# A change to a kernel

A Trainium2 kernel in raw Bass. Each change is traced through the code before it is run; then its result is given, and at the end why.

## The inputs

From the reference program:

~~~python
D_MODEL = 1024
BATCH = 1
SEQ = 512
DEPTH = 2
DEC_BATCH = 8
DEC_SEQ = 8
PAST_LEN = 2048
PAGE_SIZE = 128
N_MIXERS = 2
N_ATTN_LAYERS = (DEPTH + 1) // 2
N_GLA_LAYERS = DEPTH // 2
EPS = 1e-6
WINDOW = 128
HEAD_DIM = 64
N_HEADS = D_MODEL // HEAD_DIM
N_KV_HEADS = 4
GROUP = N_HEADS // N_KV_HEADS
Q_DIM = N_HEADS * HEAD_DIM
KV_DIM = N_KV_HEADS * HEAD_DIM
GLA_HEADS = 4
GLA_DK = D_MODEL // 2
GLA_DV = D_MODEL
GLA_DK_HEAD = GLA_DK // GLA_HEADS
GLA_DV_HEAD = GLA_DV // GLA_HEADS
GLA_GATE_RANK = 16
GLA_GATE_NORMALIZER = 16.0
GLA_CHUNK = 64
GLA_IN_DIM = 2 * GLA_DK + 2 * GLA_DV + GLA_GATE_RANK
D_FF = -(-(8 * D_MODEL) // (3 * 256)) * 256
kernel_name = 'swa_gla_hybrid_decode_step'
_drawn_inputs = setup_inputs
def setup_inputs(seed: int = 0) -> dict:
    key = jax.random.key(seed)
    ks = jax.random.split(key, 18)
    f32 = jnp.float32
    nrm = lambda k, shape, scale: jax.random.normal(k, shape, f32) * scale
    return {
        'x_prompt': nrm(ks[0], (BATCH, SEQ, D_MODEL), 1.0),
        'x_sample': nrm(ks[1], (DEC_BATCH, DEC_SEQ, D_MODEL), 1.0),
        'cache_k': nrm(ks[2], (N_ATTN_LAYERS, DEC_BATCH, WINDOW, N_KV_HEADS, HEAD_DIM), 1.0),
        'cache_v': nrm(ks[3], (N_ATTN_LAYERS, DEC_BATCH, WINDOW, N_KV_HEADS, HEAD_DIM), 1.0),
        'state_gla': nrm(ks[4], (N_GLA_LAYERS, DEC_BATCH, GLA_HEADS, GLA_DK_HEAD, GLA_DV_HEAD), 1.0),
        'norm_mix': 1.0 + nrm(ks[5], (DEPTH, D_MODEL), 0.05),
        'norm_ffn': 1.0 + nrm(ks[6], (DEPTH, D_MODEL), 0.05),
        'norm_final': 1.0 + nrm(ks[7], (D_MODEL,), 0.05),
        'w_attn_in': nrm(ks[8], (N_ATTN_LAYERS, D_MODEL, Q_DIM + 2 * KV_DIM), D_MODEL ** -0.5),
        'w_attn_out': nrm(ks[9], (N_ATTN_LAYERS, Q_DIM, D_MODEL), Q_DIM ** -0.5),
        'attn_sinks': nrm(ks[10], (N_ATTN_LAYERS, N_HEADS), 0.5),
        'w_gla_in': nrm(ks[11], (N_GLA_LAYERS, D_MODEL, GLA_IN_DIM), D_MODEL ** -0.5),
        'w_gla_gate_up': nrm(ks[12], (N_GLA_LAYERS, GLA_GATE_RANK, GLA_DK), GLA_GATE_RANK ** -0.5),
        'b_gla_gate': nrm(ks[13], (N_GLA_LAYERS, GLA_DK), 0.1),
        'gla_out_norm': 1.0 + nrm(ks[14], (N_GLA_LAYERS, GLA_DV_HEAD), 0.05),
        'w_gla_out': nrm(ks[15], (N_GLA_LAYERS, GLA_DV, D_MODEL), GLA_DV ** -0.5),
        'w_ffn_in': nrm(ks[16], (DEPTH, D_MODEL, 2 * D_FF), D_MODEL ** -0.5),
        'w_ffn_out': nrm(ks[17], (DEPTH, D_FF, D_MODEL), D_FF ** -0.5),
    }
def setup_inputs(seed=0):
    import zlib
    import numpy as np
    out = dict(_drawn_inputs(seed))
    spreads = {}
    factors = {}
    for name, (base, spread) in spreads.items():
        noise = np.random.default_rng([zlib.crc32(name.encode()), seed]).standard_normal(out[name].shape)
        drawn = base * np.exp(spread * noise) if base else spread * noise
        out[name] = __import__('jax').numpy.asarray(drawn.astype(out[name].dtype))
    for name, factor in factors.items():
        out[name] = (out[name] * factor).astype(out[name].dtype)
    return out
~~~

## The kernel

This version passes the check below. Parts that the changes do not touch are left out, as marked.

~~~python
from contextlib import ExitStack
import numpy as np
import concourse.bass as bass
from concourse import mybir
F32 = mybir.dt.float32
FR = mybir.dt.float32r
BF16 = mybir.dt.bfloat16
U8 = mybir.dt.uint8
WIDTH = {F32: 4, FR: 4, BF16: 2, U8: 1}
ALU = mybir.AluOpType
ACT = mybir.ActivationFunctionType
P = 128
D = 1024
KC = D // P
NP_TOK = 512
NB, NT = 8, 8
NS_TOK = NB * NT
N = NP_TOK + NS_TOK
H = N // 2
NQB = NP_TOK // P
TT = NQB + 1
WIN = 128
HD = 64
NKV, GRP = 4, 4
CTX = WIN + NT
GH, DK, DV = 4, 128, 256
CH = 64
NCH = NP_TOK // CH
FF = 2816
FC = FF // P
RANK = 16
EPS = 1e-6
NEG = -1.0e30
SLOPES = np.exp2(-8.0 * np.arange(1, NKV * GRP + 1, dtype=np.float32) / np.float32(NKV * GRP)).astype(np.float32)
B_V0, B_K, B_Q, B_O0 = 0, 2, 4, 12
B_F1 = [20, 121]
B_F2 = [64, 165]
B_VG, B_GATE, B_VG2, B_HEAD, B_O1 = 88, 92, 93, 97, 113
NBLK = 189
YS = 320
HI_PARTS = [(0, B_F1[0] + 2, True), (B_F1[0] + 2, B_F2[0] + 24, False),
            (B_F2[0] + 24, B_F1[1] + 2, True), (B_F1[1] + 2, NBLK, False)]
STAGE = 4
RING = 2
N_CONST, N_ATTC, N_GLAC = 11, 4, 4
class Tally:
    def __init__(self, sem, keys):
        self.sem = sem
        self.value = {k: i + 1 for i, k in enumerate(keys)}
        self.seen = 0
    def __getitem__(self, key):
        return self.value[key]
    def one(self, *key):
        self.seen += 1
        key = key[0] if len(key) == 1 else key
        assert self.value[key] == self.seen, (key, self.value[key], self.seen)
        return 1
class Chain:
    def __init__(self, eng, sem):
        self.eng, self.sem, self.n = eng, sem, 0
    def link(self, ins):
        self.n += 1
        ins.then_inc(self.sem, 1)
        self.eng.wait_ge(self.sem, self.n)
def tiles_in_order():
    out = [("K", 0), ("K", 1)] + [("Q", n) for n in range(8)] + [("gate", 0), ("q", 0), ("k", 0)]
    for h in range(GH):
        out += head_blocks(h)
    return out
def head_blocks(h):
    return [[("q", 1), ("k", 1), ("r", 0), ("r", 1)], [("q", 2), ("k", 2), ("r", 2), ("r", 3)],
            [("q", 3), ("k", 3), ("r", 4), ("r", 5)], [("r", 6), ("r", 7)]][h]
def gla_tensor_events():
    out = [("z", 0)]
    for h in range(GH):
        out += [("z", h + 1)] if h + 1 < GH else []
        out += [(w, h - 1) for w in ("y0", "y1", "ys")] if h else []
        out += [(w, h) for w in ("at", "ats", "ke", "kes", "u0", "u1", "u2", "u3", "o0", "o1", "os",
                                 "v0", "v1", "v2", "v3")]
    return out + [(w, GH - 1) for w in ("y0", "y1", "ys")]
def gla_vector_events():
    out = [(w, 0) for w in ("z", "la", "scan", "d1", "d2", "q1", "k1", "k2", "q2")]
    for h in range(GH):
        n = h + 1 < GH
        out += ([("yt", h - 1), ("lo", h - 1)] if h else []) + ([("z", h + 1)] if n else [])
        out += [(w, h) for w in ("at", "ats", "qm", "km")] + ([("la", h + 1), ("scan", h + 1)] if n else [])
        out += [("sa", h), ("sb", h)] + ([(w, h + 1) for w in ("d1", "d2", "q1", "k1", "k2")] if n else [])
        out += [(w, h) for w in ("v", "rs", "on")] + ([("q2", h + 1)] if n else [])
    return out + [("yt", GH - 1), ("lo", GH - 1)]
def gla_scalar_events():
    out = [(w, 0) for w in ("abs", "exp", "ln", "e1", "e2", "ek", "dec", "e3")]
    for h in range(GH):
        n = h + 1 < GH
        out += ([("hi", h - 1)] if h else []) + ([(w, h + 1) for w in ("abs", "exp", "ln")] if n else [])
        out += [("ke", h)] + ([(w, h + 1) for w in ("e1", "e2", "ek", "dec")] if n else [])
        out += [(w, h) for w in ("og", "sq", "rt")] + ([("e3", h + 1)] if n else [])
    return out + [("hi", GH - 1)]
def raw(ap):
    return ap.bitcast(F32)
def build(nc, io):
    with ExitStack() as es:
        def sem(name):
            return es.enter_context(nc.semaphore(name))
        arena = es.enter_context(nc.sbuf_tensor("arena", [P, 212800], U8))
        here = [16512]
        def at(name, off, shape, dt=F32):
            return nc.alloc_sbuf_tensor_at(name, shape, dt, offset=off)
        def take(nbytes):
            off = here[0]
            here[0] += (nbytes + 31) // 32 * 32
            return off
        def sb(name, shape, dt=F32):
            return at(name, take(int(np.prod(shape[1:])) * WIDTH[dt]), shape, dt)
        x = sb("x", [P, KC, N])
        xhi = sb("xhi", [P, KC, N], FR)
        xlo = sb("xlo", [P, KC, N], FR)
        wst = sb("wst", [P, STAGE, 1024])
        whi = sb("whi", [P, RING, 1024], FR)
        wlo = sb("wlo", [P, RING, 1024], FR)
# ... lines 120 to 123 left out
        ident = sb("ident", [P, P])
        mean1 = sb("mean1", [P, P])
        gains = sb("gains", [P, 5, KC])
# ... lines 127 to 129 left out
        epsc, zero = epsz[:, 0:1], epsz[:, 1:2]
        sinkp = sb("sinkp", [P, 8, 2])
# ... lines 132 to 153 left out
        QT = at("QT", r1, [P, 8, N])
        KT = at("KT", r1 + 18432, [P, 2, N])
        V = at("V", r1 + 23040, [P, TT, 256])
        OS = at("OS", r1 + 28160, [P, 2, 256])
# ... lines 158 to 163 left out
        SC = at("SC", tail + 8192, [P, 2, 2, 260])
        silr = at("silr", hhi_at, [P, KC, N])
        QK = at("QK", hlo_at, [P, KC, N])
        VG = at("VG", r1, [P, TT, D])
# ... lines 168 to 175 left out
        AT = at("AT", r2 + 9216, [P, TT, P])
        S = at("S", r2 + 11776, [P, NCH, DV])
        qm = at("qm", r2 + 19968, [P, NB, NB, NT])
        km = at("km", r2 + 22016, [NS_TOK, NB, P])
        og = at("og", r2 + 26112, [P, TT, DV])
        rz = at("rz", tail, [P, N])
        S0 = at("S0", tail + 2304, [P, NB, DV])
        cm = at("cm", tail + 10496, [P, 4 * P], U8)
        cms = at("cms", tail + 11008, [NS_TOK, NS_TOK], U8)
        eye8 = at("eye8", tail + 11072, [P, NB, NB])
        scanm = at("scanm", tail + 11328, [P, N], BF16)
        QS = sq
        gd = sq
        junk = acc
        ps = es.enter_context(nc.psum_tensor("ps", [P, 8, 512], F32))
        s_x = [sem("x_loaded0"), sem("x_loaded1")]
        s_const = sem("constants_loaded")
        s_attc = sem("attention_tables_loaded")
        s_glac = sem("gla_tables_loaded")
        s_out = sem("outputs_stored")
        arrived = [sem(f"weights_arrived{i}") for i in range(STAGE)]
        zeroed = sem("zero_written")
        hi_split = sem("weights_hi_split")
        act_split = sem("weights_hi_split_by_scalar")
        w_split = sem("weights_split")
        w_used = sem("blocks_done")
        x_new, sq_done, hi_done = sem("x_updated"), sem("squares_done"), sem("x_hi_done")
        acc_done, lo_done = sem("squares_added"), sem("x_lo_done")
# ... lines 204 to 220 left out
        ga = Tally(sem("gla_scalar"), gla_scalar_events())
        v_read = Tally(sem("v_tiles_read"), [(part, t) for part in range(3) for t in range(TT)])
        block = es.enter_context(nc.Block())
        def pair(b):
            return ps[:, b:b + 2, 0:H]
        def cols(t, c):
            return t[:, c, :].rearrange("p (a n) -> p a n", a=2)
        def halves(t):
            return t[:, :].rearrange("p (a n) -> p a n", a=2)
        @block.sync
        def _(sp):
            w = io["w_blocks"]
            for n in range(STAGE):
                sp.dma_start(wst[:, n, :], w[n]).then_inc(arrived[n], 16)
            def load(n, slot):
                sp.wait_ge(w_split, n - (STAGE - 1))
                sp.dma_start(wst[:, slot, :], w[n]).then_inc(arrived[slot], 16)
            with sp.Fori(1, NBLK // STAGE) as r:
                for slot in range(STAGE):
                    load(r * STAGE + slot, slot)
            for n in range(NBLK // STAGE * STAGE, NBLK):
                load(n, n % STAGE)
            for c in range(KC):
                sp.wait_ge(y_done, c + 1)
                sp.dma_start(io["y"][:, c, :], x[:, c, :]).then_inc(s_y, 16)
            sp.wait_ge(s_y, 16 * KC)
        @block.gpsimd
        def _(pool):
            def split(n, slot, laps, first, own, k):
                if own:
                    pool.wait_ge(arrived[slot], 16 * laps)
                    if not first:
                        pool.wait_ge(w_used, n - (RING - 1))
                    nc.gpsimd.tensor_tensor(whi[:, slot % RING, :], wst[:, slot, :], zero[:, :].broadcast_to([P, 1024]),
                                            ALU.add).then_inc(hi_split, 1)
                pool.wait_ge(hi_split if own else act_split, k)
                nc.gpsimd.tensor_tensor(wlo[:, slot % RING, :], wst[:, slot, :], raw(whi[:, slot % RING, :]),
                                        ALU.subtract).then_inc(w_split, 1)
            nc.gpsimd.memset(zero[:, :], 0.0).then_inc(zeroed, 1)
            pool.wait_ge(zeroed, 1)
            done = {True: 0, False: 0}
            for n0, n1, own in HI_PARTS:
                k0 = done[own] + 1
                laps = (n1 - n0) // STAGE
                head = range(n0, n0 + STAGE) if n0 == 0 else ()
                for n in head:
                    split(n, n % STAGE, 1, n < RING, own, k0 + n - n0)
                m0 = n0 + len(head)
                laps = (n1 - m0) // STAGE
                with pool.Fori(0, laps) as r:
                    for j in range(STAGE):
                        n = m0 + j
                        split(r * STAGE + n, n % STAGE, r + (n // STAGE + 1), False, own, r * STAGE + (k0 + n - n0))
                for n in range(m0 + laps * STAGE, n1):
                    split(n, n % STAGE, n // STAGE + 1, False, own, k0 + n - n0)
                done[own] += n1 - n0
        @block.tensor
        def _(pe):
            mm = nc.tensor.matmul
            def three(out, stat, mov, start, stop):
                mm(out, stat[0], mov[0], start=start, stop=False)
                mm(out, stat[0], mov[1], start=False, stop=False)
                return mm(out, stat[1], mov[0], start=False, stop=stop)
            def feature_block(b, slot, src, c0, nch, first, last, fresh=None, part=None):
                lo, hi = part or (0, nch)
                for c in range(lo, hi):
                    if fresh is not None:
                        pe.wait_ge(lo_done, KC * fresh + c + 1)
                    w = slice(c * P, (c + 1) * P)
                    for a in range(2):
                        s = slice(a * H, (a + 1) * H)
                        ins = three(ps[:, b + a, 0:H], (whi[:, slot, w], wlo[:, slot, w]),
                                    (src[0][:, c0 + c, s], src[1][:, c0 + c, s]),
                                    first and c == 0, last and c == nch - 1)
                return ins
            xs, hs = (xhi, xlo), (hhi, hlo)
            def tile(n, b, src, before=None):
                pe.wait_ge(w_split, n + 1)
                if before is not None:
                    pe.wait_ge(tile_read.sem, tile_read[before])
                feature_block(b, n % RING, src, 0, KC, True, True).then_inc(w_used, 1)
            def norm_sums(k, b, columns):
                pe.wait_ge(acc_done, KC * (k + 1))
                for a in range(2):
                    ins = mm(ps[:, b + a, 0:H], mean1[:, :], acc[:, a * H:(a + 1) * H], start=True, stop=True)
                if columns:
                    for t in range(TT):
                        m = min(P, N - t * P)
                        ins = mm(ps[0:m, 2, 2 * t:2 * t + 2], acc[:, t * P:t * P + m], mean1[:, 0:2],
                                 start=True, stop=True)
                ins.then_inc(norm_mm, 1)
            def v_blocks(n0, nblk, width, fresh=None):
                per = KC // nblk
                for i in range(nblk):
                    n = n0 + i
                    pe.wait_ge(w_split, n + 1)
                    for c in range(per):
                        k = i * per + c
                        if fresh is not None:
                            pe.wait_ge(lo_done, KC * fresh + k + 1)
                        w = slice(c * width, (c + 1) * width)
                        for t in range(TT):
# ... lines 323 to 327 left out
            v_blocks(B_V0, 2, 256, fresh=0)
            pe.wait_ge(s_const, 16 * N_CONST)
            norm_sums(0, 0, True)
            pe.wait_ge(std_done, 1)
# ... lines 332 to 401 left out
            def turn_out(s):
                par = s % 2
                pe.wait_ge(os_done, s - 31)
                if s >= 34:
                    pe.wait_ge(o_lo, 8 + s - 33)
                for t in range(2):
                    ins = mm(ps[:, par, t * P:(t + 1) * P], OS[:, par, t * P:(t + 1) * P], ident[:, :],
                             start=True, stop=True, is_transpose=True)
                ins.then_inc(ot_done, 1)
            for s in range(43):
                n, i = divmod(s, NQB)
                if n + 1 < 8:
                    blk = B_Q + n + 1
                    if i == 0:
                        pe.wait_ge(w_split, blk + 1)
                        pe.wait_ge(tile_read.sem, tile_read["Q", n])
                    ins = feature_block(0, blk % RING, xs, 0, KC, True, True, part=(2 * i, 2 * i + 2))
# ... lines 419 to 476 left out
            def gate_pre(h):
                if h == 0:
                    pe.wait_ge(s_glac, 16 * N_GLAC)
                else:
                    pe.wait_ge(gv.sem, gv["on", h - 2] if h > 1 else gv["z", 0])
                for a in range(2):
                    ins = mm(ps[:, 4 + a, 0:H], wup[:, h, :], gd[0:RANK, a * H:(a + 1) * H], start=True, stop=True)
                ins.then_inc(gp.sem, gp.one("z", h))
# ... lines 485 to 502 left out
            def state_updates(h):
                pe.wait_ge(ga.sem, ga["ke", h])
                pe.wait_ge(gv.sem, gv["ats", h])
                for u, (b, c) in enumerate(((6, 0), (7, 1), (4, 4), (5, 5))):
                    for i in range(2):
                        r = slice(CH * (c % 2), CH * (c % 2) + CH)
                        ins = mm(ps[:, b, i * DV:(i + 1) * DV], ke[r, (c + 2 * i) // 2, :],
                                 VG[r, (c + 2 * i) // 2, h * DV:(h + 1) * DV], start=True, stop=True)
                    ins.then_inc(gp.sem, gp.one(f"u{u}", h))
# ... lines 512 to 533 left out
            def sequence_updates(h):
                pe.wait_ge(gv.sem, gv["km", h])
                for i, b in enumerate((5, 6, 7, 4)):
                    if i == 1:
                        pe.wait_ge(ga.sem, ga["og", h])
                    for e in range(2):
                        ins = mm(ps[:, b, e * DV:(e + 1) * DV], km[:, 2 * i + e, :],
                                 VG[0:NS_TOK, NQB, h * DV:(h + 1) * DV], start=True, stop=True)
                    ins.then_inc(gp.sem, gp.one(f"v{i}", h))
            def turn_outputs(h):
                pe.wait_ge(gv.sem, gv["on", h])
                for d in range(2):
                    for t in range(NQB):
                        ins = mm(ps[:, 6 + d, t * P:(t + 1) * P], og[:, t, d * P:(d + 1) * P], ident[:, :],
                                 start=True, stop=True, is_transpose=True)
                    ins.then_inc(gp.sem, gp.one(f"y{d}", h))
                for d in range(2):
                    ins = mm(ps[:, 5, YS + d * NS_TOK:YS + (d + 1) * NS_TOK], og[0:NS_TOK, NQB, d * P:(d + 1) * P],
                             ident[0:NS_TOK, 0:NS_TOK], start=True, stop=True, is_transpose=True)
                ins.then_inc(gp.sem, gp.one("ys", h))
# ... lines 554 to 557 left out
            def project_out(m, c0, c1):
                if c0 == 0:
                    pe.wait_ge(w_split, B_O1 + m + 1)
                    pe.wait_ge(tile_read.sem, tile_read[last_in[2 * m]])
                pe.wait_ge(gv.sem, gv["lo", (c1 - 1) // 2])
                ins = feature_block(2 * m, (B_O1 + m) % RING, hs, 0, KC, True, True, part=(c0, c1))
                if c1 == KC:
                    ins.then_inc(w_used, 1)
# ... lines 566 to 596 left out
            norm_sums(4, 4, False)
        @block.vector
        def _(dve):
            chain = Chain(dve, v_chain)
            tt, ts, stt = nc.vector.tensor_tensor, nc.vector.tensor_scalar, nc.vector.scalar_tensor_tensor
            def at_chunk(m):
                return m if isinstance(m, int) else bass.ds(m, 1)
            def chunk(t, m):
                return t[:, m, :] if isinstance(m, int) else t[:, bass.ds(m, 1), :]
            def gain(k, m):
                return gains[:, k, m:m + 1] if isinstance(m, int) else gains[:, k, bass.ds(m, 1)]
            def prepare(k, m, first=False):
                dve.wait_ge(sq_done, m + (KC * k + 1))
                if first:
                    if k:
                        dve.wait_ge(norm_mm, k)
                    nc.vector.tensor_copy(acc[:, :], sq[:, :]).then_inc(acc_done, 1)
                else:
                    dve.wait_ge(acc_done, m + KC * k)
                    tt(acc[:, :], acc[:, :], sq[:, :], ALU.add).then_inc(acc_done, 1)
                if k < 4:
                    dve.wait_ge(hi_done, m + (KC * k + 1))
                    stt(chunk(xlo, m), chunk(x, m), gain(k, m), raw(chunk(xhi, m)), ALU.mult,
                        ALU.subtract).then_inc(lo_done, 1)
            def inv_rms(k, columns):
                dve.wait_ge(std_done, k + 1)
                ins = nc.vector.reciprocal(rbc[:, :], std[:, :])
                if columns:
                    nc.vector.reciprocal(rcol[:, 0:NQB], scol[:, 0:NQB])
                    ins = nc.vector.reciprocal(rcol[0:NS_TOK, NQB:TT], scol[0:NS_TOK, NQB:TT])
                ins.then_inc(rbc_done, 1)
                dve.wait_ge(rbc_done, k + 1)
            def read_values(part, last_block, dst, c0, width):
                dve.wait_ge(w_used, last_block + 1)
                for t in range(TT):
                    m = min(P, N - t * P)
                    ts(dst[0:m, t, c0:c0 + width], ps[0:m, 3 + t, 0:width], rcol[0:m, t:t + 1], None,
                       ALU.mult).then_inc(v_read.sem, v_read.one(part, t))
            def read_tile(key, n, b, dst, scale=None):
                dve.wait_ge(w_used, n + 1)
                ins = (tt(dst, pair(b), halves(rbc), ALU.mult) if scale is None else
                       stt(dst, pair(b), scale, halves(rbc), ALU.mult, ALU.mult))
                ins.then_inc(tile_read.sem, tile_read.one(*key))
            for i in range(2):
                dve.wait_ge(s_x[i], 16)
            dve.wait_ge(s_const, 16 * N_CONST)
            for m in range(KC):
                prepare(0, m, m == 0)
            inv_rms(0, True)
            read_values(0, B_V0 + 1, V, 0, 256)
            for t in range(2):
                read_tile(("K", t), B_K + t, 2 * t, cols(KT, t))
            dve.wait_ge(s_attc, 16 * N_ATTC)
            dve.wait_ge(tile_read.sem, tile_read["K", 1])
            nc.vector.tensor_copy(ktx[:, :, :, WIN:CTX],
                                  KT[:, :, NP_TOK:N].rearrange("p t (b k) -> p t b k", b=NB)).then_inc(s_ktx, 1)
            read_tile(("Q", 0), B_Q, 0, cols(QT, 0), HD ** -0.5)
            def biased(s):
                par = s % 2
                if s >= 2:
                    dve.wait_ge(pt_done, s - 1)
                if s < 32:
# ... lines 659 to 666 left out
                    chain.link(ins)
                    ts(nm[:, par, :], mx[:, par, :], -1.0, None, ALU.mult).then_inc(sm_done, 1)
                else:
                    e = s % 2
                    nc.vector.tensor_copy(SC[:, par, 0, CTX:CTX + 1], sinks[:, e:e + 1])
                    dve.wait_ge(sc_done, s + 1)
                    chain.link(nc.vector.tensor_tensor_reduce(
                        SC[:, par, 0, 0:CTX], ps[:, 3 + 2 * par, 0:CTX], sbias[:, e, :],
                        1.0, sinks[:, e:e + 1], ALU.add, ALU.max, mx[:, par, 0:1]))
                    ts(nm[:, par, 0:1], mx[:, par, 0:1], -1.0, None, ALU.mult).then_inc(sm_done, 1)
            def probs(s):
                par = s % 2
# ... lines 679 to 685 left out
                else:
                    chain.link(nc.vector.reciprocal(rd[:, par, 0:1], dn[:, par, 0:1]))
                    chain.link(ts(SC[:, par, 0, 0:CTX], SC[:, par, 0, 0:CTX], rd[:, par, 0:1], None, ALU.mult))
                    tt(pn[:, par, :, :], SC[:, par, 0, WIN:CTX].unsqueeze(1).to_broadcast([P, NB, NT]),
                       bm[:, (s - 32) // 2, :].unsqueeze(2).to_broadcast([P, NB, NT]), ALU.mult).then_inc(pr_done, 1)
            def sample_views(s, t):
                e, pb = s % 2, (s - 32) // 2
                q = slice(HD * e, HD * e + HD)
                src = ps[q, s % 2, t * P:(t + 1) * P].rearrange("p (b g j k) -> p g b j k", b=2, g=2, j=GRP)[:, t]
                tok = slice(NP_TOK + 2 * NT * pb, NP_TOK + 2 * NT * (pb + 1))
                return src, [o[q, GRP * t:GRP * (t + 1), tok].rearrange("p j (b k) -> p b j k", b=2)
                             for o in (hhi, hlo)]
            for s in range(43):
# ... lines 699 to 713 left out
                if s >= 5 and (s - 5) % NQB == 0 and (s - 5) // NQB < 8:
                    n = (s - 5) // NQB
                    dve.wait_ge(o_hi, n + 1)
                    tt(hlo[:, n, 0:NP_TOK], ps[:, 2, :], raw(hhi[:, n, 0:NP_TOK]), ALU.subtract).then_inc(o_lo, 1)
                if s >= 34 and s < 42:
                    dve.wait_ge(pv_done, s - 1)
                    if s >= 36:
                        dve.wait_ge(ot_done, s - 35)
                    nc.vector.tensor_copy(OS[:, s % 2, :], ps[:, 2, 0:256]).then_inc(os_done, 1)
                if s >= 35:
                    dve.wait_ge(o_hi, 8 + s - 34)
# ... lines 725 to 728 left out
            def add_projection(b0, k, m):
                dve.wait_ge(w_used, b0 + m + 1)
                tt(cols(x, m), pair(2 * (m % 2)), cols(x, m), ALU.add).then_inc(x_new, 1)
                prepare(k, m, m == 0)
            for m in range(KC):
                add_projection(B_O0, 1, m)
            def ffn(l):
                k = 2 * l + 1
                inv_rms(k, False)
                def hidden(f, first):
                    dve.wait_ge(w_used, f * 2 + (B_F1[l] + 1))
                    if not first:
                        dve.wait_ge(silu_done[l], f)
                    tt(halves(gs), pair(0), halves(rbc), ALU.mult).then_inc(g_read[l], 1)
                    dve.wait_ge(w_used, f * 2 + (B_F1[l] + 2))
                    dve.wait_ge(silu_done[l], f + 1)
                    tt(halves(h32), pair(2), halves(sg), ALU.mult).then_inc(u_read[l], 1)
                    dve.wait_ge(h_hi[l], f + 1)
                    tt(chunk(hlo, f), h32[:, :], raw(chunk(hhi, f)), ALU.subtract).then_inc(h_lo[l], 1)
                hidden(0, True)
                with dve.Fori(1, FC) as f:
                    hidden(f, False)
                def down(m, odd, first):
                    dve.wait_ge(w_used, m * 3 + (B_F2[l] + 3))
                    tt(halves(gs), pair(2 * odd), halves(rbc), ALU.mult).then_inc(d_mul[l], 1)
                    dve.wait_ge(d_mul[l], m + 1)
                    tt(chunk(x, m), gs[:, :], chunk(x, m), ALU.add).then_inc(x_new, 1)
                    prepare(k + 1, m, first and not odd)
                for m in range(2):
# ... lines 758 to 766 left out
            tt(gd[0:RANK, :].rearrange("p (a n) -> p a n", a=2), ps[0:RANK, 0:2, 0:H],
               rbc[0:RANK, :].rearrange("p (a n) -> p a n", a=2),
               ALU.mult).then_inc(tile_read.sem, tile_read.one("gate", 0))
            read_values(2, B_HEAD - 1, VG, 512, 512)
            dve.wait_ge(s_glac, 16 * N_GLAC)
            nc.vector.tensor_copy(cm[:, :], q1[:, 0:NQB * P])
            nc.vector.tensor_copy(cms[:, :], k1[0:NS_TOK, 0:NS_TOK])
            chain.link(nc.vector.tensor_copy(scanm[:, :], q2[:, :]))
            def prompt_view(t):
                return t[:, 0:NP_TOK].rearrange("p (c k) -> p c k", k=CH)
            def sample_view(t):
                return t[:, NP_TOK:N].rearrange("p (c k) -> p c k", k=NT)
            def sig(ins, key, h):
                ins.then_inc(gv.sem, gv.one(key, h))
            def gates(h):
                dve.wait_ge(gp.sem, gp["z", h])
                if h >= 2:
                    dve.wait_ge(gv.sem, gv["lo", h - 2])
                ts(halves(t1), pair(4), bgate[:, h:h + 1], None, ALU.add).then_inc(gv.sem, gv.one("z", h))
            def decay(h):
                dve.wait_ge(ga.sem, ga["ln", h])
                stt(t1[:, :], t1[:, :], 0.0, t2[:, :], ALU.min, ALU.subtract).then_inc(gv.sem, gv.one("la", h))
                dve.wait_ge(gv.sem, gv["la", h])
                nc.vector.tensor_tensor_scan(bb[:, h % 2, :], scanm[:, :], t1[:, :], 0.0, ALU.mult,
                                             ALU.add).then_inc(gv.sem, gv.one("scan", h))
            def decayed(h):
# ... lines 793 to 801 left out
                dve.wait_ge(ga.sem, ga["e1", h])
                tt(q1[:, :], q1[:, :], QK[:, 2 * h, :], ALU.mult).then_inc(gv.sem, gv.one("q1", h))
                dve.wait_ge(ga.sem, ga["e2", h])
                tt(k1[:, :], k1[:, :], QK[:, 2 * h + 1, :], ALU.mult).then_inc(gv.sem, gv.one("k1", h))
                dve.wait_ge(ga.sem, ga["ek", h])
                tt(k2[:, :], k2[:, :], QK[:, 2 * h + 1, :], ALU.mult).then_inc(gv.sem, gv.one("k2", h))
            def carried(h):
                dve.wait_ge(ga.sem, ga["e3", h])
                tt(q2[:, :], q2[:, :], QK[:, 2 * h, :], ALU.mult).then_inc(gv.sem, gv.one("q2", h))
            def read_block(key, n, b):
                kind, i = key
                if kind == "q":
                    read_tile(key, n, b, cols(QK, 2 * i), DK ** -0.5)
                elif kind == "k":
                    read_tile(key, n, b, cols(QK, 2 * i + 1))
                else:
                    if i:
                        dve.wait_ge(silr_done, i)
                    read_tile(key, n, b, halves(rz))
# ... lines 821 to 839 left out
            def masked_scores(h):
                if h:
                    dve.wait_ge(gp.sem, gp["os", h - 1])
                dve.wait_ge(gp.sem, gp["at", h])
                sig(nc.vector.copy_predicated(AT[:, 0:NQB, :], cm[:, :].rearrange("p (t k) -> p t k", k=P),
                                              ps[:, 6, :].rearrange("p (t k) -> p t k", k=P)), "at", h)
                dve.wait_ge(gp.sem, gp["ats", h])
                sig(nc.vector.copy_predicated(AT[0:NS_TOK, NQB, 0:NS_TOK], cms[:, :],
                                              ps[0:NS_TOK, 7, 0:NS_TOK]), "ats", h)
            def by_sequence(h):
                dve.wait_ge(gv.sem, gv["q2", h])
                sig(tt(qm[:, :, :, :], sample_view(q2).unsqueeze(1).to_broadcast([P, NB, NB, NT]),
                       eye8[:, :, :].unsqueeze(3).to_broadcast([P, NB, NB, NT]), ALU.mult), "qm", h)
                if h:
                    dve.wait_ge(gp.sem, gp["v3", h - 1])
                dve.wait_ge(ga.sem, ga["ke", h])
                sig(tt(km[:, :, :], ke[0:NS_TOK, NQB, :].unsqueeze(1).to_broadcast([NS_TOK, NB, P]),
                       km1[:, :].unsqueeze(2).to_broadcast([NS_TOK, NB, P]), ALU.mult), "km", h)
# ... lines 858 to 876 left out
            def sequence_states(h):
                dve.wait_ge(gp.sem, gp["v3", h])
                for b in range(NB):
                    ins = stt(S0[:, b, :], S0[:, b, :], dcol[:, h % 2, 8 + b:9 + b],
                              ps[:, (5, 6, 7, 4)[b // 2], (b % 2) * DV:(b % 2 + 1) * DV], ALU.mult, ALU.add)
                sig(ins, "v", h)
            def normed(h):
                dve.wait_ge(ga.sem, ga["rt", h])
                nc.vector.reciprocal(ss[:, 1, 0:NQB], ss[:, 1, 0:NQB])
                sig(nc.vector.reciprocal(ss[0:NS_TOK, 1, NQB:TT], ss[0:NS_TOK, 1, NQB:TT]), "rs", h)
                dve.wait_ge(gv.sem, gv["rs", h])
                for t in range(TT):
                    m = P if t < NQB else NS_TOK
                    ins = ts(og[0:m, t, :], og[0:m, t, :], ss[0:m, 1, t:t + 1], None, ALU.mult)
                sig(ins, "on", h)
# ... lines 892 to 923 left out
            for m in range(KC):
                stt(x[:, m, :], x[:, m, :], gains[:, 4, m:m + 1], rbc[:, :], ALU.mult, ALU.mult).then_inc(y_done, 1)
        @block.scalar
        def _(act):
            chain = Chain(act, a_chain)
            fn = nc.scalar.activation
            def chunk(t, m):
                return t[:, m, :] if isinstance(m, int) else t[:, bass.ds(m, 1), :]
            def gain(k, m):
                return gains[:, k, m:m + 1] if isinstance(m, int) else gains[:, k, bass.ds(m, 1)]
            def prepare(k, m, first=False):
                if k:
                    act.wait_ge(x_new, m + (KC * (k - 1) + 1))
                if k or not first:
                    act.wait_ge(acc_done, m + KC * k)
                fn(sq[:, :] if isinstance(m, int) else sq[:, :].unsqueeze(1), chunk(x, m),
                   ACT.Square).then_inc(sq_done, 1)
                if k < 4:
                    fn(chunk(xhi, m), chunk(x, m), ACT.Copy, scale=gain(k, m)).then_inc(hi_done, 1)
            def rms(k, b, columns):
                act.wait_ge(norm_mm, k + 1)
                ins = fn(halves(std), pair(b), ACT.Sqrt, bias=epsc[:, :])
                if columns:
                    fn(scol[:, 0:NQB], ps[:, 2, 0:2 * NQB].rearrange("p (t e) -> p t e", e=2)[:, :, 0], ACT.Sqrt,
                       bias=epsc[:, :])
                    ins = fn(scol[0:NS_TOK, NQB:TT], ps[0:NS_TOK, 2, 2 * NQB:2 * NQB + 1], ACT.Sqrt,
                             bias=epsc[0:NS_TOK, :])
                ins.then_inc(std_done, 1)
            for i in range(2):
                c = slice(i * KC // 2, (i + 1) * KC // 2)
                act.dma_start(x[:, c, :], io["x"][:, c, :]).then_inc(s_x[i], 16)
            consts = (("gains", gains), ("epsc", epsc), ("mean1", mean1), ("ident", ident), ("sinkp", sinkp),
                      ("sinks", sinks), ("bm", bm), ("bgate", bgate), ("gnorm", gnorm), ("wup", wup), ("km1", km1))
            for name, t in consts:
                act.dma_start(t[tuple(slice(None) for _ in t.shape)], io[name]).then_inc(s_const, 16)
            assert len(consts) == N_CONST
            for dst, name in ((ktx[:, :, :, 0:WIN], "ktx"), (bias[:, :, :], "bias"), (sbias[:, :, :], "sbias"),
                              (Vc[:, :, :], "vc")):
                act.dma_start(dst, io[name]).then_inc(s_attc, 16)
            act.dma_start(io["k_kept"], io["k_cache"][:, NT:WIN, :]).then_inc(s_out, 16)
            act.dma_start(io["v_kept"], io["v_cache"][:, NT:WIN, :]).then_inc(s_out, 16)
            act.wait_ge(s_const, 16 * N_CONST)
            for m in range(KC):
                if m % (KC // 2) == 0:
                    act.wait_ge(s_x[m // (KC // 2)], 16)
                prepare(0, m, m == 0)
            rms(0, 0, True)
            act.wait_ge(tile_read.sem, tile_read["K", 1])
            act.dma_start(io["k_new"], KT[:, :, NP_TOK - WIN:N]).then_inc(s_out, 16)
            act.dma_start(io["v_new"][0:P, :], V[:, NQB - 1, :]).then_inc(s_out, 16)
            act.dma_start(io["v_new"][P:P + NS_TOK, :], V[0:NS_TOK, NQB, :]).then_inc(s_out, 16)
            def exps(s):
                par = s % 2
                act.wait_ge(sm_done, s + 1)
                if s < 32:
                    c0 = 0 if s % NQB else P
                    for hd in range(2):
                        ins = fn(SC[:, par, hd, c0:257], SC[:, par, hd, c0:257], ACT.Exp, bias=nm[:, par, hd:hd + 1],
                                 accum_out=dn[:, par, hd:hd + 1])
                else:
                    ins = fn(SC[:, par, 0, 0:CTX + 1], SC[:, par, 0, 0:CTX + 1], ACT.Exp, bias=nm[:, par, 0:1],
                             accum_out=dn[:, par, 0:1])
                ins.then_inc(ex_done, 1)
# ... lines 987 to 999 left out
            for s in range(43):
# ... lines 1001 to 1004 left out
                if s >= 5 and (s - 5) % NQB == 0 and (s - 5) // NQB < 8:
                    n = (s - 5) // NQB
                    act.wait_ge(pv_done, NQB * (n + 1))
                    fn(hhi[:, n, 0:NP_TOK], ps[:, 2, :], ACT.Copy).then_inc(o_hi, 1)
                if s >= 35:
                    act.wait_ge(ot_done, s - 34)
# ... lines 1011 to 1020 left out
            def ffn(l):
                k = 2 * l + 1
                rms(k, 4, False)
                def hidden(f, first):
                    act.wait_ge(g_read[l], f + 1)
                    if not first:
                        act.wait_ge(u_read[l], f)
                    fn(sg[:, :], gs[:, :], ACT.Silu).then_inc(silu_done[l], 1)
                    act.wait_ge(u_read[l], f + 1)
                    fn(chunk(hhi, f), h32[:, :] if isinstance(f, int) else h32[:, :].unsqueeze(1),
                       ACT.Copy).then_inc(h_hi[l], 1)
                n0 = B_F1[l] + 2
                def split(j, r=0):
                    n = n0 + j
                    act.wait_ge(arrived[n % STAGE], (r + (n // STAGE + 1)) * 16)
                    act.wait_ge(w_used, r * STAGE + (n - (RING - 1)))
                    fn(whi[:, n % RING, :], wst[:, n % STAGE, :], ACT.Copy).then_inc(act_split, 1)
                for f in range(2):
                    split(2 * f)
# ... lines 1040 to 1053 left out
            for dst, name in ((q1[:, 0:NQB * P], "cm"), (k1[0:NS_TOK, 0:NS_TOK], "cms"), (q2[:, :], "scanm"),
                              (eye8[:, :, :], "eye8")):
                act.dma_start(dst, io[name]).then_inc(s_glac, 16)
            act.dma_start(S0[:, :, :], io["s0"][0]).then_inc(s_s0in, 16)
            rms(2, 0, True)
            def log_term(h):
                act.wait_ge(gv.sem, gv["z", h])
                fn(t2[:, :], t1[:, :], ACT.Abs).then_inc(ga.sem, ga.one("abs", h))
                act.wait_ge(ga.sem, ga["abs", h])
                fn(t2[:, :], t2[:, :], ACT.Exp, scale=-1.0).then_inc(ga.sem, ga.one("exp", h))
                act.wait_ge(ga.sem, ga["exp", h])
                fn(t2[:, :], t2[:, :], ACT.Ln, bias=1.0).then_inc(ga.sem, ga.one("ln", h))
            def decays(h):
                b, g = bb[:, h % 2, :], 1.0 / 16.0
                if h:
                    act.wait_ge(gp.sem, gp["kes", h - 1])
                act.wait_ge(gv.sem, gv["d1", h])
                fn(q1[:, :], t1[:, :], ACT.Exp, scale=g).then_inc(ga.sem, ga.one("e1", h))
                fn(k1[:, :], t1[:, :], ACT.Exp, scale=-g).then_inc(ga.sem, ga.one("e2", h))
                act.wait_ge(gv.sem, gv["d2", h])
                fn(k2[:, :], t2[:, :], ACT.Exp, scale=g).then_inc(ga.sem, ga.one("ek", h))
                fn(dcol[:, h % 2, 0:8], b[:, CH - 1:NP_TOK:CH], ACT.Exp, scale=g)
                fn(dcol[:, h % 2, 8:16], b[:, NP_TOK + NT - 1:N:NT], ACT.Exp, scale=g
                   ).then_inc(ga.sem, ga.one("dec", h))
            def decay_in(h):
                if h:
                    act.wait_ge(gp.sem, gp["o1", h - 1])
                    act.wait_ge(gv.sem, gv["qm", h - 1])
                fn(q2[:, :], bb[:, h % 2, :], ACT.Exp, scale=1.0 / 16.0).then_inc(ga.sem, ga.one("e3", h))
            log_term(0)
            decays(0)
            decay_in(0)
            def output_hi(h):
                act.wait_ge(gv.sem, gv["yt", h])
                for d, y in enumerate((t1, t2)):
                    ins = fn(hhi[:, 2 * h + d, :], y[:, :], ACT.Copy)
                ins.then_inc(ga.sem, ga.one("hi", h))
            def turned_keys(h):
                if h:
                    act.wait_ge(gp.sem, gp["v3", h - 1])
                act.wait_ge(gp.sem, gp["ke", h])
                fn(ke[:, 0:NQB, :], ps[:, 4, :].rearrange("p (t k) -> p t k", k=P), ACT.Copy)
                act.wait_ge(gp.sem, gp["kes", h])
                fn(ke[0:NS_TOK, NQB, :], ps[0:NS_TOK, 5, 0:P], ACT.Copy).then_inc(ga.sem, ga.one("ke", h))
            def outputs(h):
                for o in range(2):
                    act.wait_ge(gp.sem, gp[f"o{o}", h])
                    fn(og[:, 2 * o:2 * o + 2, :], ps[:, 6 + o, :].rearrange("p (t k) -> p t k", k=DV), ACT.Copy)
                act.wait_ge(gp.sem, gp["os", h])
                fn(og[0:NS_TOK, NQB, :], ps[0:NS_TOK, 4, 0:DV], ACT.Copy).then_inc(ga.sem, ga.one("og", h))
                act.wait_ge(ga.sem, ga["og", h])
                for t in range(TT):
# ... lines 1106 to 1112 left out
                fn(ss[0:NS_TOK, 1, NQB:TT], ss[0:NS_TOK, 0, NQB:TT], ACT.Sqrt, scale=1.0 / DV,
                   bias=epsc[0:NS_TOK, :]).then_inc(ga.sem, ga.one("rt", h))
            for h in range(GH):
                ahead = head_blocks(h)
# ... lines 1117 to 1151 left out
def tables():
# ... lines 1153 to 1170 left out
    t["cm"] = np.tile(((s // CH == q // CH) & (s <= q)).astype(f), (1, 4))
# ... lines 1172 to 1178 left out
def tiles_of(w):
    k = w.shape[1] // P
    return w.reshape(w.shape[0] // P, P, k, P).transpose(2, 1, 0, 3)
def weight_blocks(w_attn_in, w_attn_out, w_gla_in, w_gla_out, w_ffn_in, w_ffn_out):
    out = []
    def add(a):
        a = np.ascontiguousarray(a).reshape(a.shape[0], P, -1)
        if a.shape[2] < 1024:
            a = np.concatenate([a, np.zeros((a.shape[0], P, 1024 - a.shape[2]), a.dtype)], 2)
        out.append(a)
    def moving(w, per):
        add(w.reshape(KC // per, per, P, w.shape[1]).transpose(0, 2, 1, 3))
    def ffn(l):
        g, u = tiles_of(w_ffn_in[l][:, :FF]), tiles_of(w_ffn_in[l][:, FF:])
        add(np.stack([g, u], 1).reshape(2 * FC, P, KC * P))
        d = np.concatenate([w_ffn_out[l], np.zeros((2 * P, D), w_ffn_out.dtype)], 0)
        add(d.reshape(3, KC, P, KC, P).transpose(3, 0, 2, 1, 4).reshape(3 * KC, P, KC * P))
# ... lines 1196 to 1212 left out
def by_feature(a):
    a = np.moveaxis(a, -1, 0)
    return np.moveaxis(a.reshape((KC, P) + a.shape[1:]), 0, 1)
def kernel(x_prompt, x_sample, cache_k, cache_v, state_gla, norm_mix, norm_ffn, norm_final,
# ... lines 1217 to 1242 left out
    io = {k: nc.dram_tensor(k + "_in", v.shape, mybir.dt.from_np(v.dtype), kind="ExternalInput").ap()
# ... lines 1244 to 1247 left out
    for k, shape in outs.items():
        io[k] = nc.dram_tensor(k + "_out", shape, F32, kind="ExternalOutput").ap()
# ... lines 1250 to 1255 left out
    def window(kept, new):
        return heads(np.concatenate([kept, new[WIN:].reshape(NB, NT, 256)], 1))
# ... lines 1258 to 1263 left out
~~~

## The check

Each version is built for the chip and then run in the instruction-level simulator with its race detector on. The run must end, and the outputs must be finite and agree with the reference within bounds. A version can fail by a data race, a semaphore race, a deadlock, NaN or inf, wrong values, a read of memory that it has not written, or a refusal by the build. The simulator fills memory that was never written with NaN and refuses most reads of bytes that still belong to an earlier tile.

## Change 1, to the kernel above

~~~diff
--- before.py
+++ after.py
@@ -38,11 +38,11 @@
 B_VG, B_GATE, B_VG2, B_HEAD, B_O1 = 88, 92, 93, 97, 113
 NBLK = 189
 YS = 320
-HI_PARTS = [(0, B_F1[0] + 2, True), (B_F1[0] + 2, B_F2[0] + 24, False),
+HI_PARTS = [(1, B_F1[0] + 2, True), (B_F1[0] + 2, B_F2[0] + 24, False),
             (B_F2[0] + 24, B_F1[1] + 2, True), (B_F1[1] + 2, NBLK, False)]
 STAGE = 4
 RING = 2
-N_CONST, N_ATTC, N_GLAC = 11, 4, 4
+N_CONST, N_ATTC, N_GLAC = 10, 4, 4
 class Tally:
     def __init__(self, sem, keys):
         self.sem = sem
@@ -188,7 +188,8 @@
         gd = sq
         junk = acc
         ps = es.enter_context(nc.psum_tensor("ps", [P, 8, 512], F32))
-        s_x = [sem("x_loaded0"), sem("x_loaded1")]
+        s_x = [sem(f"x_loaded{i}") for i in range(2)]
+        s_gain = sem("gains_loaded")
         s_const = sem("constants_loaded")
         s_attc = sem("attention_tables_loaded")
         s_glac = sem("gla_tables_loaded")
@@ -230,7 +231,11 @@
         @block.sync
         def _(sp):
             w = io["w_blocks"]
-            for n in range(STAGE):
+            sp.dma_start(wst[:, 0, :], w[0]).then_inc(arrived[0], 16)
+            for n in range(1, STAGE):
+                if n == 2:
+                    for c in range(2, KC):
+                        sp.dma_start(x[:, c, :], io["x"][:, c, :]).then_inc(s_x[c % 2], 16)
                 sp.dma_start(wst[:, n, :], w[n]).then_inc(arrived[n], 16)
             def load(n, slot):
                 sp.wait_ge(w_split, n - (STAGE - 1))
@@ -262,9 +267,11 @@
             for n0, n1, own in HI_PARTS:
                 k0 = done[own] + 1
                 laps = (n1 - n0) // STAGE
-                head = range(n0, n0 + STAGE) if n0 == 0 else ()
+                head = range(n0, n0 + STAGE) if n0 < STAGE else ()
+                if n0 < STAGE:
+                    pool.wait_ge(w_split, n0)
                 for n in head:
-                    split(n, n % STAGE, 1, n < RING, own, k0 + n - n0)
+                    split(n, n % STAGE, n // STAGE + 1, n < RING, own, k0 + n - n0)
                 m0 = n0 + len(head)
                 laps = (n1 - m0) // STAGE
                 with pool.Fori(0, laps) as r:
@@ -606,6 +613,10 @@
             def gain(k, m):
                 return gains[:, k, m:m + 1] if isinstance(m, int) else gains[:, k, bass.ds(m, 1)]
             def prepare(k, m, first=False):
+                if k < 4:
+                    dve.wait_ge(hi_done, m + (KC * k + 1))
+                    stt(chunk(xlo, m), chunk(x, m), gain(k, m), raw(chunk(xhi, m)), ALU.mult,
+                        ALU.subtract).then_inc(lo_done, 1)
                 dve.wait_ge(sq_done, m + (KC * k + 1))
                 if first:
                     if k:
@@ -614,10 +625,6 @@
                 else:
                     dve.wait_ge(acc_done, m + KC * k)
                     tt(acc[:, :], acc[:, :], sq[:, :], ALU.add).then_inc(acc_done, 1)
-                if k < 4:
-                    dve.wait_ge(hi_done, m + (KC * k + 1))
-                    stt(chunk(xlo, m), chunk(x, m), gain(k, m), raw(chunk(xhi, m)), ALU.mult,
-                        ALU.subtract).then_inc(lo_done, 1)
             def inv_rms(k, columns):
                 dve.wait_ge(std_done, k + 1)
                 ins = nc.vector.reciprocal(rbc[:, :], std[:, :])
@@ -637,11 +644,14 @@
                 ins = (tt(dst, pair(b), halves(rbc), ALU.mult) if scale is None else
                        stt(dst, pair(b), scale, halves(rbc), ALU.mult, ALU.mult))
                 ins.then_inc(tile_read.sem, tile_read.one(*key))
-            for i in range(2):
-                dve.wait_ge(s_x[i], 16)
+            dve.wait_ge(arrived[0], 16)
+            chain.link(nc.vector.tensor_copy(whi[:, 0, :], wst[:, 0, :]))
+            tt(wlo[:, 0, :], wst[:, 0, :], raw(whi[:, 0, :]), ALU.subtract).then_inc(w_split, 1)
+            dve.wait_ge(s_gain, 16)
+            for m in range(KC):
+                dve.wait_ge(s_x[m % 2], 16 * (m // 2 + 1))
+                prepare(0, m, m == 0)
             dve.wait_ge(s_const, 16 * N_CONST)
-            for m in range(KC):
-                prepare(0, m, m == 0)
             inv_rms(0, True)
             read_values(0, B_V0 + 1, V, 0, 256)
             for t in range(2):
@@ -934,12 +944,12 @@
             def prepare(k, m, first=False):
                 if k:
                     act.wait_ge(x_new, m + (KC * (k - 1) + 1))
+                if k < 4:
+                    fn(chunk(xhi, m), chunk(x, m), ACT.Copy, scale=gain(k, m)).then_inc(hi_done, 1)
                 if k or not first:
                     act.wait_ge(acc_done, m + KC * k)
                 fn(sq[:, :] if isinstance(m, int) else sq[:, :].unsqueeze(1), chunk(x, m),
                    ACT.Square).then_inc(sq_done, 1)
-                if k < 4:
-                    fn(chunk(xhi, m), chunk(x, m), ACT.Copy, scale=gain(k, m)).then_inc(hi_done, 1)
             def rms(k, b, columns):
                 act.wait_ge(norm_mm, k + 1)
                 ins = fn(halves(std), pair(b), ACT.Sqrt, bias=epsc[:, :])
@@ -949,10 +959,14 @@
                     ins = fn(scol[0:NS_TOK, NQB:TT], ps[0:NS_TOK, 2, 2 * NQB:2 * NQB + 1], ACT.Sqrt,
                              bias=epsc[0:NS_TOK, :])
                 ins.then_inc(std_done, 1)
-            for i in range(2):
-                c = slice(i * KC // 2, (i + 1) * KC // 2)
-                act.dma_start(x[:, c, :], io["x"][:, c, :]).then_inc(s_x[i], 16)
-            consts = (("gains", gains), ("epsc", epsc), ("mean1", mean1), ("ident", ident), ("sinkp", sinkp),
+            act.dma_start(gains[:, :, :], io["gains"]).then_inc(s_gain, 16)
+            for c in range(2):
+                act.dma_start(x[:, c, :], io["x"][:, c, :]).then_inc(s_x[c], 16)
+            act.wait_ge(s_gain, 16)
+            for m in range(KC):
+                act.wait_ge(s_x[m % 2], 16 * (m // 2 + 1))
+                prepare(0, m, m == 0)
+            consts = (("epsc", epsc), ("mean1", mean1), ("ident", ident), ("sinkp", sinkp),
                       ("sinks", sinks), ("bm", bm), ("bgate", bgate), ("gnorm", gnorm), ("wup", wup), ("km1", km1))
             for name, t in consts:
                 act.dma_start(t[tuple(slice(None) for _ in t.shape)], io[name]).then_inc(s_const, 16)
@@ -963,10 +977,6 @@
             act.dma_start(io["k_kept"], io["k_cache"][:, NT:WIN, :]).then_inc(s_out, 16)
             act.dma_start(io["v_kept"], io["v_cache"][:, NT:WIN, :]).then_inc(s_out, 16)
             act.wait_ge(s_const, 16 * N_CONST)
-            for m in range(KC):
-                if m % (KC // 2) == 0:
-                    act.wait_ge(s_x[m // (KC // 2)], 16)
-                prepare(0, m, m == 0)
             rms(0, 0, True)
             act.wait_ge(tile_read.sem, tile_read["K", 1])
             act.dma_start(io["k_new"], KT[:, :, NP_TOK - WIN:N]).then_inc(s_out, 16)
~~~

### Trace

1. The hunks in order:
   - `HI_PARTS` starts at block 1. `N_CONST` falls to 10.
   - Semaphore `s_gain` is added; `s_x` stays a pair.
   - Sync: block 0 is loaded first, then block 1, then `x` chunks 2 to 7 onto `s_x[c % 2]`, then blocks 2 and 3.
   - Pool: the head becomes `range(1, 5)`, with a wait on `w_split` and a computed `laps`.
   - Vector `prepare`: `xlo` now comes before the squares.
   - Vector start: block 0 is split into `whi[:, 0]` and `wlo[:, 0]`; there are waits on `s_gain` and on `s_x[m % 2]`; the `s_const` wait moves down.
   - Scalar `prepare`: `xhi` comes before `sq`.
   - Scalar start: `gains`, then `x` chunks 0 and 1, then the eight `prepare` calls, then ten constants. The old loop is removed.

2. Constants. The new tuple holds epsc, mean1, ident, sinkp, sinks, bm, bgate, gnorm, wup and km1, which is ten. The assert holds, and every wait on `s_const` asks for 160, the whole total. `gains` has `s_gain` with one DMA of 16. Both Scalar and Vector wait for 16 before `gain(0, m)` is read, so the gains are covered.

3. Pool counts. For the first part n0 = 1, n1 = 22, k0 = 1.
   - The wait is `pool.wait_ge(w_split, 1)`, met by the Vector split of block 0.
   - n = 1: slot 1, `arrived[1]` 16, `first` true, own count 1.
   - n = 2: slot 2, ring 0, `w_used` 1, count 2. n = 3: `w_used` 2, count 3.
   - n = 4: slot 0, `laps` = 2, so `arrived[0]` 32, `w_used` 3, count 4. This is where the computed `laps` is needed.
   - m0 = 5, laps = 17 // 4 = 4. At r = 0, j = 0 it is block 5, slot 1, `arrived[1]` 32, count 5. At r = 3, j = 3 it is block 20, slot 0, `arrived[0]` 16·(3 + 3) = 96, right for the sixth load, count 20.
   - The tail is block 21, count 21. `done[True]` becomes 21, and the next own part starts at k0 = 22. All counts match the increments of `hi_split`.

4. Does `w_split` have two producers that can be confused? Vector gives the first increment, and Pool issues its own increments only after the wait for 1. So value 1 can mean only block 0, and value n + 1 means block n. For block 4, Sync waits for `w_split` 1, which comes after Vector's last read of `wst[:, 0, :]`. This one is ordered.

5. Vector's split of block 0. `chain.link` waits on the copy before `raw(whi[:, 0, :])` is read. `arrived[0]` at 16 has exactly one DMA possible, since the load of block 4 waits for `w_split`. The operands are SBUF and the output dtype is FR, the one Pool writes. Whether a Vector copy rounds fp32 to fp32r as the earlier add of zero did is not stated in the Trainium skill. That is left as a lesser risk.

6. The reordered `prepare`. On Scalar, `hi(m)` is issued, then `acc_done` m + 8k is waited for, which Vector reaches in its previous `prepare`. On Vector, `hi_done` m + 8k + 1 is met before Scalar reaches that wait, then `sq_done`. No cycle forms. For k = 1, m = 0, `xhi` is now written after only `x_new` 1. That increment follows `w_used` for `B_O0`, whose matmuls come later in the Tensor engine's program order than the `xs` reads of the Q tiles. So the reads of the old `xhi` have finished. The same waits cover `xlo`. For k = 0 there are no earlier readers. `sq` keeps its wait on `acc_done`.

7. Now the `x` chunks. The writers on `s_x[0]` are:
   - Scalar queue: `act.dma_start(x[:, c, :], ...).then_inc(s_x[c], 16)` with c = 0.
   - Sync queue: `sp.dma_start(x[:, c, :], ...).then_inc(s_x[c % 2], 16)` with c = 2, 4, 6.

   On `s_x[1]` they are c = 1 from Scalar and c = 3, 5, 7 from Sync. All go out at the start; does any wait stand between them? The Sync code has none before the loop, and Scalar has none between `gains` and chunk 1. So four DMAs are in flight on each semaphore at once.

8. The waits on both engines are `wait_ge(s_x[m % 2], 16 * (m // 2 + 1))`, with these meanings:
   - m = 0: `s_x[0]` ≥ 16, meant as chunk 0. Chunk 2's 16, or a mix of partial counts from chunks 0, 2, 4 and 6, meets it as well.
   - m = 1: `s_x[1]` ≥ 16, meant as chunk 1; chunks 3, 5 and 7 can supply it.
   - m = 4: `s_x[0]` ≥ 48, meant as chunks 0, 2 and 4; chunks 0, 2 and 6 give 48 too.
   - m = 6: 64, the full total, safe. m = 7: 64, safe.

9. Does queue order rescue m = 0 to 5? Chunks 0 and 2 are issued by different engines with nothing between them. Even for 2, 4 and 6 on one queue, the Trainium skill's DMA page says that completion is not in order per issuing engine, and that two DMAs in flight which share a semaphore let a wait pass before the earlier one has fully landed, because the later one's engine increments fill the count. It asks for one semaphore per in-flight slot. The code does the opposite here.

10. The earlier version had one DMA per `s_x` entry, each with a wait for 16, so no such ambiguity existed. The other multi-DMA semaphores shown (`s_const`, `s_attc`, `s_glac`, `s_y`) are waited on at their totals. The intermediate thresholds on `s_x` are new with this change.

11. The consequence in data is that Scalar's `fn(chunk(xhi, 0), chunk(x, 0), ...)` may read chunk 0 while its DMA still writes. The same flaw thus has a data-race face, but its direct form is a wait that different increments can meet, present on every schedule as a property of the semaphore.

12. Weighing. Pool counting, constants, the `prepare` order and the shared `w_split` producers all close. The rounding of the Vector copy stays open and would show only in values at the end. The waits on `s_x[0]` and `s_x[1]` for m = 0 to 5 are met first, at the very start of the run, and a race detector should report them there. The forecast is a semaphore race on `s_x`, with a data race on `x` as the nearest alternative label.

Verdict before the run: it fails with a semaphore race (chance of passing: 5 in 100).

### Result

The version failed with a semaphore race.

~~~text
SemaphoreRace: Activation (I-6808) waits for semaphore $100 x_loaded0 >= 16, which can be met by Activation (I-6804) (incremented it to 16) and also by SP (I-124) (incremented it to 64): on hardware the wait may pass after either.
~~~

## Trying a fix

Steps 7 to 9 found it: Activation's wait for `x_loaded0` >= 16 (I-6808) counts its own chunk 0 (I-6804, to 16), but SP's chunks 2, 4 and 6 share the semaphore; I-124 takes it to 64. `x_loaded1` and Vector's waits have the same slip.

~~~diff
--- before.py
+++ after.py
@@ -189,5 +189,5 @@
         junk = acc
         ps = es.enter_context(nc.psum_tensor("ps", [P, 8, 512], F32))
-        s_x = [sem(f"x_loaded{i}") for i in range(2)]
+        s_x = [sem(f"x_loaded{i}") for i in range(KC)]
         s_gain = sem("gains_loaded")
         s_const = sem("constants_loaded")
@@ -236,5 +236,5 @@
                 if n == 2:
                     for c in range(2, KC):
-                        sp.dma_start(x[:, c, :], io["x"][:, c, :]).then_inc(s_x[c % 2], 16)
+                        sp.dma_start(x[:, c, :], io["x"][:, c, :]).then_inc(s_x[c], 16)
                 sp.dma_start(wst[:, n, :], w[n]).then_inc(arrived[n], 16)
             def load(n, slot):
@@ -650,5 +650,5 @@
             dve.wait_ge(s_gain, 16)
             for m in range(KC):
-                dve.wait_ge(s_x[m % 2], 16 * (m // 2 + 1))
+                dve.wait_ge(s_x[m], 16)
                 prepare(0, m, m == 0)
             dve.wait_ge(s_const, 16 * N_CONST)
@@ -965,5 +965,5 @@
             act.wait_ge(s_gain, 16)
             for m in range(KC):
-                act.wait_ge(s_x[m % 2], 16 * (m // 2 + 1))
+                act.wait_ge(s_x[m], 16)
                 prepare(0, m, m == 0)
             consts = (("epsc", epsc), ("mean1", mean1), ("ident", ident), ("sinkp", sinkp),
~~~

Each of the eight chunks gets its own semaphore with one DMA, so 16 is the full total and can name only that chunk, on both engines. The load order and issuing queues stay. Six more semaphores are taken. The Vector copy into `whi[:, 0, :]` and the reordered `prepare` remain the chief places for a hidden second fault; both appear ordered. Chance of passing: 88 in 100.

The patched version passed the check.

The pass confirms that a semaphore for each of the eight chunks, waited on at 16, satisfies the check; the patched version was not run on a chip. It cures the fault and keeps the chunked load on two queues and the early prepares, at the price of six more semaphores. Waiting for 64 on each of the two old semaphores before the first `prepare` would remove the ambiguity too, since 64 is the full total; it was not run, and no `prepare` could then start until the whole load had landed.

## Why change 1 failed

The Trainium skill's page "DMA: Bandwidth & Descriptors" gives the rule: a wait that is meant for one DMA needs a semaphore that no other DMA in flight raises, because completion is not in order and each of up to 16 engines adds its own part. Before the change each `s_x` entry had one DMA, which protected these lines.

By that page a chip is open to harm: `xhi`, `xlo` or `sq` could be computed from stale `x`.

The trace in hindsight. Steps 7 to 9 decided the case and hold. Recounted, the Pool counts of step 3 hold too: block 20 waits for 96 and has count 20, and block 21 has count 21. Step 6 places the `B_O0` matmuls after the reads of `xhi` although those lines are left out, and it looks for earlier readers only at k = 0 and at k = 1 with m = 0. Step 10's list of the other semaphores with several DMAs leaves out `arrived`, which is waited on below its final total. That is safe because `load` waits for `w_split` at n - 3, so the next increment of a slot is ordered after the waits for the block before it. Its reordered `prepare` and step 5's Vector copy into `whi` both stand in the patched version. The pass settles that they satisfy the check, values included; rounding on a chip stays open. The data race named in step 11 has the same root, and the patched version shows none.

To carry over. When a load is cut into several DMAs that share a semaphore, and above all when two queues issue them, list every increment that can be in flight at each wait; a threshold below the total of those increments does not say which transfer landed when no wait stands between the transfers. Give each transfer its own semaphore, wait for the full total, or order the later transfer after the wait.
